# A change to a kernel

A Trainium2 kernel in raw Bass. Each change is traced through the code before it is run; then its result is given, and at the end why.

## The inputs

From the reference program:

~~~python
D_MODEL = 1024
BATCH = 1
SEQ = 512
DEPTH = 1
N_MEM = 256
D_RNN = D_MODEL
N_LRU_HEADS = 8
LRU_BLOCK = D_RNN // N_LRU_HEADS
LRU_CONV = 4
LRU_C = 8.0
D_CONV = D_MODEL
SC_CONV = 3
N_XHEADS = 4
XHEAD_DIM = D_MODEL // N_XHEADS
D_FF = 3 * D_MODEL
FFN_CONV = 3
LN_EPS = 1e-5
DN_ALPHA = (2.0 * DEPTH) ** 0.25
DN_BETA = (8.0 * DEPTH) ** -0.25
IN_SPLITS = [D_RNN, D_RNN, D_CONV, D_CONV, D_CONV, D_MODEL, D_MODEL]
IN_COLS = sum(IN_SPLITS)
kernel_name = "hawk_shortconv_gated_hybrid_deepnorm"
_drawn_inputs = setup_inputs
def setup_inputs(seed: int = 0) -> dict:
    key = jax.random.key(seed)
    ks = iter(jax.random.split(key, 40))
    def nrm(shape, scale):
        return jax.random.normal(next(ks), shape, jnp.float32) * scale
    def gain(shape):
        return 1.0 + nrm(shape, 0.02)
    L = DEPTH
    x = nrm((BATCH, SEQ, D_MODEL), 1.0)
    mem = nrm((BATCH, N_MEM, D_MODEL), 1.0)
    a_c = jax.random.uniform(next(ks), (L, D_RNN), jnp.float32, 0.9, 0.999)
    p = a_c ** (1.0 / LRU_C)
    lru_lambda = jnp.log(p) - jnp.log1p(-p)
    return {
        "x": x,
        "mem": mem,
        "w_in": nrm((L, D_MODEL, IN_COLS), D_MODEL ** -0.5),
        "lru_conv_w": nrm((L, LRU_CONV, D_RNN), LRU_CONV ** -0.5),
        "lru_conv_b": nrm((L, D_RNN), 0.02),
        "w_rgate": nrm((L, N_LRU_HEADS, LRU_BLOCK, LRU_BLOCK), LRU_BLOCK ** -0.5),
        "b_rgate": nrm((L, D_RNN), 0.02),
        "w_igate": nrm((L, N_LRU_HEADS, LRU_BLOCK, LRU_BLOCK), LRU_BLOCK ** -0.5),
        "b_igate": nrm((L, D_RNN), 0.02),
        "lru_lambda": lru_lambda,
        "w_lru_out": nrm((L, D_RNN, D_MODEL), DN_BETA * D_RNN ** -0.5),
        "sc_conv_w": nrm((L, SC_CONV, D_CONV), SC_CONV ** -0.5),
        "w_sc_out": nrm((L, D_CONV, D_MODEL), DN_BETA * D_CONV ** -0.5),
        "b_merge": nrm((L, 2, D_MODEL), 0.02),
        "w_mix_out": nrm((L, D_MODEL, D_MODEL), DN_BETA * D_MODEL ** -0.5),
        "ln1_g": gain((L, D_MODEL)),
        "ln1_b": nrm((L, D_MODEL), 0.02),
        "w_q": nrm((L, D_MODEL, D_MODEL), D_MODEL ** -0.5),
        "w_k": nrm((L, D_MODEL, D_MODEL), D_MODEL ** -0.5),
        "w_v": nrm((L, D_MODEL, D_MODEL), DN_BETA * D_MODEL ** -0.5),
        "w_xo": nrm((L, D_MODEL, D_MODEL), DN_BETA * D_MODEL ** -0.5),
        "ln2_g": gain((L, D_MODEL)),
        "ln2_b": nrm((L, D_MODEL), 0.02),
        "w_ffn_gate": nrm((L, D_MODEL, D_FF), D_MODEL ** -0.5),
        "w_ffn_up": nrm((L, D_MODEL, D_FF), DN_BETA * D_MODEL ** -0.5),
        "ffn_conv_w": nrm((L, FFN_CONV, D_FF), FFN_CONV ** -0.5),
        "ffn_conv_b": nrm((L, D_FF), 0.02),
        "w_ffn_down": nrm((L, D_FF, D_MODEL), DN_BETA * D_FF ** -0.5),
        "ln3_g": gain((L, D_MODEL)),
        "ln3_b": nrm((L, D_MODEL), 0.02),
    }
def setup_inputs(seed=0):
    import zlib
    import numpy as np
    out = dict(_drawn_inputs(seed))
    spreads = {}
    factors = {'lru_conv_b': 28.564,
     'w_rgate': 28.24,
     'b_rgate': 64.0,
     'b_igate': 200.0,
     'lru_lambda': 23.104,
     'b_merge': 39.46,
     'ln1_g': 2.815,
     'ln1_b': 2.808,
     'ln2_g': 2.687,
     'ln2_b': 2.783,
     'ffn_conv_b': 8.0,
     'ln3_g': 20.613,
     'ln3_b': 22.031,
     'w_igate': 8.0}
    for name, (base, spread) in spreads.items():
        noise = np.random.default_rng([zlib.crc32(name.encode()), seed]).standard_normal(out[name].shape)
        drawn = base * np.exp(spread * noise) if base else spread * noise
        out[name] = __import__('jax').numpy.asarray(drawn.astype(out[name].dtype))
    for name, factor in factors.items():
        out[name] = (out[name] * factor).astype(out[name].dtype)
    return out
~~~

## The kernel

This version passes the check below. Parts that the changes do not touch are left out, as marked.

~~~python
from contextlib import ExitStack
import numpy as np
import concourse.bass as bass
from concourse import mybir
from concourse.alu_op_type import AluOpType as ALU
F32 = mybir.dt.float32
F32R = mybir.dt.float32r
ACT = mybir.ActivationFunctionType
AX = mybir.AxisListType
P = 128
S = 512
D = 1024
NM = 256
KC = D // P
ST = S // P
NH = 4
HD = D // NH
FF = 3 * D
SEG = 4
NSEG = FF // P // SEG
TW = 1024
RAW = 4
HALF = D // 2
ALPHA = 2.0 ** 0.25
EPS = 1e-5
GELU_C = 0.7978845608028654
GELU_A = 0.044715
# ... lines 28 to 31 left out
N_MIX = N_L4 + KC
N_MEM = N_MIX + KC
N_K = N_MEM + 4
N_Q = N_K + KC
N_V = N_Q + KC
N_XO = N_V + KC
N_FFN = N_XO + KC
SEG_TILES = 3 * SEG
N_ALL = N_FFN + NSEG * SEG_TILES
# ... lines 41 to 43 left out
T_K = T_L4 + KC
T_Q = T_K + KC
T_FFN = T_Q + KC
G_V = 8
G_XO = 12
G_FFN = 20
C_CW, C_CB, C_BR, C_BI, C_LAM, C_SW, C_BM, C_FF = 0, 32, 40, 48, 56, 64, 88, 104
C_ALL = C_FF + NSEG * 16
D_HBR, D_HBI, D_HBM, D_C4, D_NC4 = 0, 8, 16, 32, 40
def build(nc, xt, xtok, memt, stream, gates, params, lnrows, out):
    with ExitStack() as ctx:
        def sb(name, shape, dt=F32):
            return ctx.enter_context(nc.sbuf_tensor(name, shape, dt))
        def sem(name):
            return ctx.enter_context(nc.semaphore(name))
# ... lines 59 to 66 left out
        par = sb("par", [P, C_ALL])
        der = sb("der", [P, 48])
# ... lines 69 to 74 left out
        with nc.sbuf_tensor("side1", [P, KC, S], F32) as side1:
# ... lines 76 to 78 left out
        with ExitStack() as region:
            def t1(name, shape=(P, S), dt=F32):
                return region.enter_context(nc.sbuf_tensor(name, list(shape), dt))
# ... lines 82 to 93 left out
            hst = t1("hst")
            setup = t1("setup", (P, 64))
        with ExitStack() as region:
            side2 = region.enter_context(nc.sbuf_tensor("side2", [P, KC, S], F32))
            cc = region.enter_context(nc.sbuf_tensor("cc", [P, S], F32))
            prod = region.enter_context(nc.sbuf_tensor("prod", [P, S], F32))
            cv = region.enter_context(nc.sbuf_tensor("cv", [P, S], F32))
            sco = region.enter_context(nc.sbuf_tensor("sco", [P, S], F32))
        with ExitStack() as region:
            m_hi = region.enter_context(nc.sbuf_tensor("m_hi", [P, KC, NM], F32R))
            m_lo = region.enter_context(nc.sbuf_tensor("m_lo", [P, KC, NM], F32R))
            with nc.sbuf_tensor("rows1", [P, 2, D], F32) as rows1:
                pass
            probs = region.enter_context(nc.sbuf_tensor("probs", [P, 2, D], F32))
        with ExitStack() as region:
            rows2 = region.enter_context(nc.sbuf_tensor("rows2", [P, 2, D], F32))
            rows3 = region.enter_context(nc.sbuf_tensor("rows3", [P, 2, D], F32))
            cg = region.enter_context(nc.sbuf_tensor("cg", [P, S], F32))
            fg = region.enter_context(nc.sbuf_tensor("fg", [P, S], F32))
            hf = region.enter_context(nc.sbuf_tensor("hf", [P, S], F32))
        ps = ctx.enter_context(nc.psum_tensor("ps", [P, 8, 512], F32))
        raw_loaded = [sem(f"raw_loaded{i}") for i in range(RAW)]
        par_loaded = sem("par_loaded")
        x_loaded = sem("x_loaded")
        rows_loaded = sem("rows_loaded")
        out_stored = sem("out_stored")
        hi_ready = sem("hi_ready")
        lo_ready = sem("lo_ready")
        tile_done = sem("tile_done")
        group_done = sem("group_done")
        head_loaded = sem("head_loaded")
        head_hi = sem("head_hi")
        head_lo = sem("head_lo")
        ident_ready = sem("ident_ready")
        prep = sem("prep")
        prep_exp = sem("prep_exp")
        one_ready = sem("one_ready")
        conv0_ready = sem("conv0_ready")
        taps = sem("taps")
        u_ready = sem("u_ready")
        uhi_ready = sem("uhi_ready")
        ulo_ready = sem("ulo_ready")
        gsq_ready = sem("gsq_ready")
        gp1_ready = sem("gp1_ready")
        gp2_ready = sem("gp2_ready")
        gth_ready = sem("gth_ready")
        ge_ready = sem("ge_ready")
        glru_ready = sem("glru_ready")
        ri_ready = sem("ri_ready")
        guard_ready = sem("guard_ready")
# ... lines 144 to 198 left out
        A_MERGED, A_Q, A_ATT = KC, 2 * KC, 3 * KC
        B_LN1, B_P, B_LN2 = 2 * ST, 4 * ST, 6 * ST
        def bank2(b):
            return ps[:, b:b + 2, :].rearrange("p b (k c) -> p (b k) c", c=P)
        K_BANK = (0, 1, 6, 7)
        K_AND_TURNS = (("k", 0), ("k", 1), ("k", 2), ("turn", 0), ("k", 3), ("turn", 1), ("k", 4), ("turn", 2),
                       ("k", 5), ("turn", 3), ("k", 6), ("k", 7))
        TURN_BANK = (2, 4, 2, 4)
        S_BANK = (2, 4, 0, 4)
        V_BANK = (6, 7, 2, 3)
        XO_BANK = (0, 1, 4, 5)
# ... lines 210 to 213 left out
            def load(n, slot, src, width=TW, reuse=True):
                if reuse:
                    sp.wait_ge(lo_ready, n - RAW + 1)
                sp.dma_start(raw[:, slot, 0:width], src).then_inc(raw_loaded[slot], 16)
# ... lines 218 to 249 left out
        def _(pe):
            mm = nc.tensor.matmul
            def three(o, lhs, rhs, first, last):
                mm(o, lhs[0], rhs[0], start=first, stop=False)
                mm(o, lhs[0], rhs[1], start=False, stop=False)
                return mm(o, lhs[1], rhs[0], start=False, stop=last)
            def wcol(slot, k, width=P):
                w = slice(k * width, (k + 1) * width)
                return w_hi[:, slot, w], w_lo[:, slot, w]
            def act_of(hi, lo, k, cols=slice(0, S)):
                return hi[:, k, cols], lo[:, k, cols]
            def column_part(slot, bank, hi, lo, cols, k_wait=None, ks=range(KC)):
                for k in ks:
                    if k_wait:
                        k_wait(k)
                    last = three(ps[:, bank, cols], wcol(slot, k), act_of(hi, lo, k, cols), k == 0, k == KC - 1)
                return last
            def column_tile(slot, n, bank, hi, lo, width=S, k_wait=None):
                pe.wait_ge(lo_ready, n + 1)
                column_part(slot, bank, hi, lo, slice(0, width), k_wait).then_inc(tile_done, 1)
            pe.wait_ge(ident_ready, 2)
            for _ in range(WARM):
                mm(ps[:, 7, 0:P], ident[:, :], ident[:, :], start=True, stop=True)
            def lru_gates(c, first):
                if not first:
                    pe.wait_ge(glru_ready, c)
                pe.wait_ge(lo_ready, 4 * c + N_L1 + 4)
                before = KC - 1 if first else 2
                column_part(3, 2, a_hi, a_lo, slice(0, S), ks=range(before))
                pe.wait_ge(ulo_ready, c + 1)
                if not first:
                    pe.wait_ge(ri_ready, 2 * c)
                for g in range(2):
                    last = three(ps[:, 4 + g, :], wcol(2, g), (u_hi[:, :], u_lo[:, :]), True, True)
                last.then_inc(tile_done, 1)
                column_part(3, 2, a_hi, a_lo, slice(0, S), ks=range(before, KC)).then_inc(tile_done, 1)
            HEAD_WAITS = {0: (head_lo, 2), 1: (lo_ready, 1), 2: (lo_ready, 3), 4: (lo_ready, 4), 6: (lo_ready, 5)}
            def head_wait(k):
                if k in HEAD_WAITS:
                    pe.wait_ge(*HEAD_WAITS[k])
            column_part(0, 0, a_hi, a_lo, slice(0, S), head_wait).then_inc(tile_done, 1)
            column_tile(1, 5, 1, a_hi, a_lo)
            lru_gates(0, True)
            with pe.Fori(1, KC) as c:
                pe.wait_ge(u_ready, c)
                column_tile(0, 4 * c + N_L1, 0, a_hi, a_lo)
                pe.wait_ge(ge_ready, c)
                column_tile(1, 4 * c + N_L1 + 1, 1, a_hi, a_lo)
                lru_gates(c, False)
            pe.wait_ge(u_ready, KC)
            pe.wait_ge(ge_ready, KC)
            pe.wait_ge(glru_ready, KC)
            for d in range(LRU_AHEAD):
                pe.wait_ge(lo_ready, N_L2 + d + 1)
                column_part(d, d, b_hi, b_lo, slice(0, S), (lambda k: pe.wait_ge(ghlo_ready, k + 1)) if d == 0 else None,
                            range(KC - 1))
            pe.wait_ge(ghlo_ready, KC)
            for d in range(LRU_AHEAD):
                column_part(d, d, b_hi, b_lo, slice(0, S), ks=range(KC - 1, KC)).then_inc(tile_done, 1)
            pe.wait_ge(ri_ready, 2 * KC)
            for d in range(LRU_AHEAD, KC):
                column_tile(d, N_L2 + d, d, b_hi, b_lo)
            def sc_chunk(c, first):
                for p, read in enumerate((cc_ready, prod_ready, sco_ready, gsc_ready)):
                    if first:
                        pe.wait_ge(ylru_read, p + 1)
                    else:
                        pe.wait_ge(read, c)
                    column_tile(p, 4 * c + N_L3 + p, p, a_hi, a_lo)
            sc_chunk(0, True)
            with pe.Fori(1, KC) as c:
                sc_chunk(c, False)
            for d in range(KC):
# ... lines 323 to 326 left out
                column_tile(d, N_L4 + d, (d + 4) % 8, b_hi, b_lo,
                            k_wait=(lambda k: pe.wait_ge(sclo_ready, k + 1)) if d == 0 else None)
            def row_group(slots, n0, bank, hi, lo, cols, k_wait=None):
                for k in range(KC):
                    if k % 2 == 0 and n0 is not None:
                        pe.wait_ge(lo_ready, n0 + k // 2 + 1)
                    if k_wait:
                        k_wait(k)
                    last = three(ps[:, bank, :], act_of(hi, lo, k, cols),
                                 wcol(slots + k // 2, k % 2, HALF), k == 0, k == KC - 1)
                last.then_inc(group_done, 1)
            def turn(src, dst_bank, ks=range(KC)):
                o = bank2(dst_bank)
                for k in ks:
                    last = nc.tensor.transpose(o[:, k, :], src[:, k * P:(k + 1) * P], ident[:, :])
                return last
            for h in range(2):
                for t in range(ST):
                    pe.wait_ge(ysc_read, (5 if h == 0 else 1) + t)
                    row_group(4 * h, N_MIX + 4 * h if t == 0 else None, 4 * h + t, a_hi, a_lo,
                              slice(t * P, (t + 1) * P),
                              k_wait=(lambda k: pe.wait_ge(alo_ready, k + 1)) if h == t == 0 else None)
            for what, j in K_AND_TURNS:
                if what == "k":
# ... lines 351 to 369 left out
            def scores(t):
                if t == ST - 1:
                    pe.wait_ge(blo_ready, B_LN1 + 4)
                o = ps[:, S_BANK[t]:S_BANK[t] + 2, :].rearrange("p b (h m) -> p (b h) m", m=NM)
                for h in range(NH):
                    for j in range(2):
                        k = 2 * h + j
                        kt = slice(k * NM, (k + 1) * NM)
                        last = three(o[:, h, :], act_of(a_hi, a_lo, k, slice(t * P, (t + 1) * P)),
                                     (kv_hi[:, kt], kv_lo[:, kt]), j == 0, j == 1)
                last.then_inc(scores_done, 1)
            def v_group(g):
                h, m = g // 2, g % 2
                if g < 2:
                    pe.wait_ge(klo_ready, 7 + g)
                else:
                    pe.wait_ge(blo_ready, B_LN1 + 2)
                row_group(4 * h, N_V + 4 * h if m == 0 else None, V_BANK[g], m_hi, m_lo,
                          slice(m * P, (m + 1) * P))
            def turn_probs(t):
                pe.wait_ge(probs_ready, t + 1)
                turn(probs[:, t % 2, :], S_BANK[t]).then_inc(probs_turned, 1)
# ... lines 392 to 406 left out
            for g in range(KC):
                if g < 4:
                    pe.wait_ge(vlo_ready, max(2, g + 1))
                else:
                    pe.wait_ge(alo_ready, A_Q + g - 3)
# ... lines 412 to 417 left out
            def xo_group(h, t):
                if h == 1:
                    pe.wait_ge(alo_ready, A_Q + 5 + t)
                row_group(4 * h, N_XO + 4 * h if t == 0 else None, (V_BANK if h else XO_BANK)[t], a_hi, a_lo,
                          slice(t * P, (t + 1) * P),
                          k_wait=(lambda k: pe.wait_ge(alo_ready, A_Q + k + 1)) if h == t == 0 else None)
            def turn_ln2(t):
                if t < ST - 1:
                    pe.wait_ge(pre_ready, 2 * ST + (2, 4, ST + 2)[t])
                else:
                    pe.wait_ge(blo_ready, B_P + 4)
                pe.wait_ge(y_ready, ST + t + 1 + (t == ST - 1))
                turn(resid[:, t, :], LN2_BANK[t]).then_inc(turned, 1)
# ... lines 431 to 439 left out
            UP_N = (0, 1, 2, 3, 5, 6, 8, 9)
            DOWN_N = (4, 7, 10, 11)
            def ffn_pair(q, j, first):
                if not (first and j < 2):
                    pe.wait_ge(cg_ready, 4 * q + j - 1)
                column_tile((2 * j) % 4, 12 * q + N_FFN + UP_N[2 * j], j % 2, b_hi, b_lo)
                if not (first and j < 2):
                    pe.wait_ge(hf_ready, 4 * q + j - 1)
                column_tile((2 * j + 1) % 4, 12 * q + N_FFN + UP_N[2 * j + 1], 2 + j % 2, b_hi, b_lo)
            def ffn_first_pair():
                pe.wait_ge(blo_ready, B_P + 4)
                pe.wait_ge(lo_ready, N_FFN + 2)
                column_part(0, 0, b_hi, b_lo, slice(0, 2 * P))
                pe.wait_ge(pre_ready, 3 * ST + 3)
                column_part(1, 2, b_hi, b_lo, slice(0, 2 * P))
                turn_ln2(3)
                pe.wait_ge(blo_ready, B_P + 6)
                column_part(0, 0, b_hi, b_lo, slice(2 * P, 3 * P))
                pe.wait_ge(blo_ready, B_LN2)
                column_part(0, 0, b_hi, b_lo, slice(3 * P, S)).then_inc(tile_done, 1)
                column_part(1, 2, b_hi, b_lo, slice(2 * P, S)).then_inc(tile_done, 1)
            def down(q, g, j):
                t, h = g // 2, g % 2
                return three(ps[:, 4 + g % 4, :], act_of(a_hi, a_lo, j, slice(t * P, (t + 1) * P)),
                             wcol(4 + j, h, HALF), j == 0, j == SEG - 1)
            def ffn_segment(q, first):
                for j in range(SEG):
                    if first and j == 0:
# ... lines 468 to 471 left out
                for g in range(2):
                    if not first:
                        pe.wait_ge(acc_ready, 8 * q + g - 3)
                    for j in range(SEG - 1):
# ... lines 476 to 481 left out
                for g in range(2, 2 * ST):
                    if not (first and g < 4):
                        pe.wait_ge(acc_ready, 8 * q + g - 3)
                    for j in range(SEG):
# ... lines 486 to 491 left out
        def _(act):
            fn = nc.scalar.activation
            def split_hi(n, rslot, dst, free=None, width=TW):
                if free:
                    act.wait_ge(free[0], free[1])
                act.wait_ge(raw_loaded[rslot], 16 * (n // RAW) + 16 if isinstance(n, int) else 4 * (n - rslot) + 16)
                fn(dst, raw[:, rslot, 0:width], ACT.Copy).then_inc(hi_ready, 1)
            def w_split(n, rslot, slot, free=None, width=TW):
                split_hi(n, rslot, w_hi[:, slot, 0:width], free, width)
            def col(base, c):
                return par[:, base:base + KC][:, bass.ds(c, 1)]
            def dcol(base, c):
                return der[:, base:base + KC][:, bass.ds(c, 1)]
            def x_part(i):
                return a_hi[:, 2 * i:2 * i + 2, :].rearrange("p k s -> p (k s)")
            act.dma_start(par[:, :], params).then_inc(par_loaded, 16)
            act.wait_ge(head_loaded, 32)
            fn(a_hi[:, 0, :], raw[:, 0, 0:HALF], ACT.Copy).then_inc(head_hi, 1)
            fn(w_hi[:, 0, 0:HALF], raw[:, 1, 0:HALF], ACT.Copy).then_inc(head_hi, 1)
            act.wait_ge(raw_loaded[0], 16)
            fn(a_hi[:, 1, :], raw[:, 0, HALF:TW], ACT.Copy).then_inc(hi_ready, 1)
            act.wait_ge(raw_loaded[1], 16)
            fn(w_hi[:, 0, HALF:TW], raw[:, 1, HALF:TW], ACT.Copy).then_inc(hi_ready, 1)
            split_hi(2, 2, x_part(1))
            split_hi(3, 3, x_part(2))
            split_hi(4, 0, x_part(3))
            w_split(5, 1, 1)
            w_split(6, 2, 2, width=2 * P)
            def lru_decay(c):
                act.wait_ge(guard_ready, c + 1)
                fn(dec[:, :], t_r[:, :], ACT.Exp, scale=dcol(D_NC4, c), bias=dcol(D_NC4, c)).then_inc(dec_ready, 1)
                fn(mult[:, 1:S], t_r[:, 1:S], ACT.Tanh, scale=dcol(D_C4, c), bias=dcol(D_C4, c)).then_inc(th_ready, 1)
            def lru_sqrt(c):
                act.wait_ge(m2_ready, c + 1)
                fn(mult[:, 1:S], mult[:, 1:S], ACT.Sqrt).then_inc(mult_ready, 1)
            def lru_conv0(c, first):
                if not first:
                    act.wait_ge(iu_ready, c)
                act.wait_ge(tile_done, 4 * c + 1)
                fn(u[:, :], ps[:, 0, :], ACT.Identity, scale=col(C_CW, c), bias=col(C_CB, c)).then_inc(conv0_ready, 1)
            def lru_out_hi(c):
                act.wait_ge(gh_ready, c + 1)
                fn(b_hi[:, c, :], hst[:, :], ACT.Copy).then_inc(ghhi_ready, 1)
            def lru_chunk(c, first, last):
                w_split(4 * c + N_L1 + 3, 3, 3, None if first else (tile_done, 4 * c))
                if first:
                    act.wait_ge(par_loaded, 16)
                else:
                    lru_out_hi(c - 1)
                lru_conv0(c, first)
                if first:
                    act.wait_ge(prep, 3)
                    fn(setup[:, 16:24], setup[:, 8:16], ACT.Exp).then_inc(prep_exp, 1)
                w_split(4 * c + N_L1 + 4, 0, 0, (tile_done, 4 * c + 1))
                act.wait_ge(u_ready, c + 1)
                fn(u_hi[:, :], u[:, :], ACT.Copy).then_inc(uhi_ready, 1)
                act.wait_ge(tile_done, 4 * c + 2)
                fn(gpoly[:, :], ps[:, 1, :], ACT.Square).then_inc(gsq_ready, 1)
                w_split(4 * c + N_L1 + 5, 1, 1, (tile_done, 4 * c + 2))
                act.wait_ge(gp2_ready, c + 1)
                fn(gth[:, :], gpoly[:, :], ACT.Tanh, scale=GELU_C).then_inc(gth_ready, 1)
                if first:
                    act.wait_ge(prep, PREP_STEPS)
                act.wait_ge(tile_done, 4 * c + 3)
                fn(t_r[:, :], ps[:, 4, :], ACT.Tanh, scale=0.5, bias=dcol(D_HBR, c)).then_inc(ri_ready, 1)
                fn(t_i[:, :], ps[:, 5, :], ACT.Tanh, scale=0.5, bias=dcol(D_HBI, c)).then_inc(ri_ready, 1)
                lru_decay(c)
                w_split(4 * c + N_L1 + 6, 2, 2, (tile_done, 4 * c + 3), TW if last else 2 * P)
                lru_sqrt(c)
                act.wait_ge(tile_done, 4 * c + 4)
                fn(side1[:, c, :], ps[:, 2, :], ACT.Tanh, scale=0.5, bias=dcol(D_HBM, c)).then_inc(glru_ready, 1)
            lru_chunk(0, True, False)
            with act.Fori(1, KC - 1) as c:
                lru_chunk(c, False, False)
            lru_chunk(KC - 1, False, True)
            w_split(N_L2 + 3, 3, 3, (tile_done, T_L2))
            lru_out_hi(KC - 1)
            for d in range(1, KC):
                n = N_L2 + d + 3
                if d + 3 < KC:
                    w_split(n, n % 4, d + 3)
                else:
                    w_split(n, n % 4, d + 3 - KC, (tile_done, T_L2 + d + 3 - KC + 1))
            def sc_chunk(c, first):
                t = 4 * c + T_L3
                w_split(4 * c + N_L3 + 3, 3, 3, (tile_done, t if not first else T_L2 + 4))
                if not first:
                    act.wait_ge(prod_ready, c)
                act.wait_ge(tile_done, t + 1)
# ... lines 581 to 588 left out
                act.wait_ge(tile_done, t + 4)
                fn(side2[:, c, :], ps[:, 3, :], ACT.Tanh, scale=0.5, bias=dcol(D_HBM + 8, c)).then_inc(gsc_ready, 1)
            sc_chunk(0, True)
            with act.Fori(1, KC) as c:
# ... lines 593 to 609 left out
            def ln_sqrt(i):
                act.wait_ge(var_ready, i + 1)
                t = i % ST
                fn(rstd[:, t, 1:2], rstd[:, t, 0:1], ACT.Sqrt).then_inc(rstd_ready, 1)
# ... lines 614 to 618 left out
            def turned_hi(bank, t, half):
                fn(b_hi[:, 4 * half:4 * half + 4, t * P:(t + 1) * P],
                   bank2(bank)[:, 4 * half:4 * half + 4, :], ACT.Copy).then_inc(bhi_ready, 1)
# ... lines 622 to 640 left out
            def exps(t):
                act.wait_ge(negmax_ready, t + 1)
                if t >= 2:
                    act.wait_ge(probs_turned, t - 1)
                o = ps[:, S_BANK[t]:S_BANK[t] + 2, :].rearrange("p b (h m) -> p (b h) m", m=NM)
                for h in range(NH):
                    fn(probs[:, t % 2, h * NM:(h + 1) * NM], o[:, h, :], ACT.Exp, scale=HD ** -0.5,
                       bias=mx[:, t % 2, h:h + 1], accum_out=sums[:, t % 2, h:h + 1]).then_inc(exp_ready, 1)
            def probs_hi(t):
                act.wait_ge(probs_turned, t + 1)
                for half in range(2):
                    turned_hi(S_BANK[t], t, half)
            def v_hi(g):
                h, m = g // 2, g % 2
                act.wait_ge(group_done, G_V + g + 1)
                fn(kv_hi[:, m * D + h * HALF:m * D + (h + 1) * HALF], ps[:, V_BANK[g], :],
                   ACT.Copy).then_inc(vhi_ready, 1)
# ... lines 658 to 689 left out
            def ln2_hi(t):
                act.wait_ge(turned, ST + t + 1)
                for half in range(2):
                    turned_hi(LN2_BANK[t], t, half)
# ... lines 694 to 699 left out
            def ffn_segment(q, last):
                n, t = 12 * q + N_FFN, 8 * q + T_FFN
                def prm(i):
                    return par[:, bass.ds(16 * q + (C_FF + i), 1)]
                def conv0(j):
                    act.wait_ge(tile_done, t + 2 * j + 1)
                    fn(cg[:, :], ps[:, j % 2, :], ACT.Identity, scale=prm(j), bias=prm(12 + j)).then_inc(cg0_ready, 1)
                def gelu(j):
                    act.wait_ge(cg_ready, 4 * q + j + 1)
                    fn(fg[:, :], cg[:, :], ACT.Gelu_apprx_tanh).then_inc(fg_ready, 1)
                def h_hi(j):
                    act.wait_ge(hf_ready, 4 * q + j + 1)
                    fn(a_hi[:, j, :], hf[:, :], ACT.Copy).then_inc(hhi_ready, 1)
# ... lines 713 to 731 left out
                h_hi(3)
                if not last:
                    for p in range(4):
                        w_split(n + 12 + p, p, p, (tile_done, t + 5 + p))
# ... lines 736 to 741 left out
        def _(dve):
            v = nc.vector
            def split_lo(n, rslot, hi, lo, width=TW):
                dve.wait_ge(hi_ready, n + 1)
                v.tensor_tensor(lo, raw[:, rslot, 0:width], hi.bitcast(F32), ALU.subtract).then_inc(lo_ready, 1)
            def w_split(n, rslot, slot, width=TW):
                split_lo(n, rslot, w_hi[:, slot, 0:width], w_lo[:, slot, 0:width], width)
            def col(base, c):
                return par[:, base:base + KC][:, bass.ds(c, 1)]
            def x_split(n, rslot, i):
                hi, lo = (z[:, 2 * i:2 * i + 2, :].rearrange("p k s -> p (k s)") for z in (a_hi, a_lo))
                split_lo(n, rslot, hi, lo)
            def prep_steps():
                neg, nabs, z, den, rec, s, s2, pl = (setup[:, 8 * i:8 * i + 8] for i in range(8))
                lam = par[:, C_LAM:C_LAM + 8]
                yield lambda: v.tensor_scalar(neg, lam, -1.0, None, ALU.mult)
                yield lambda: v.tensor_tensor(nabs, lam, neg, ALU.min)
                yield lambda: v.tensor_scalar(neg, neg, 0.0, None, ALU.max)
                yield lambda: v.tensor_scalar(den, z, 2.0, None, ALU.add)
                yield lambda: v.reciprocal(rec, den)
                yield lambda: v.tensor_tensor(s, z, rec, ALU.mult)
                yield lambda: v.tensor_tensor(s2, s, s, ALU.mult)
                yield lambda: v.tensor_scalar(pl, s2, 1.0 / 17, None, ALU.mult)
                for m in (15, 13, 11, 9, 7, 5, 3):
                    yield lambda m=m: v.scalar_tensor_tensor(pl, pl, 1.0 / m, s2, ALU.add, ALU.mult)
                yield lambda: v.scalar_tensor_tensor(pl, pl, 1.0, s, ALU.add, ALU.mult)
                yield lambda: v.scalar_tensor_tensor(pl, pl, 2.0, neg, ALU.mult, ALU.add)
                yield lambda: v.tensor_scalar(der[:, D_C4:D_C4 + 8], pl, 4.0, None, ALU.mult)
                yield lambda: v.tensor_scalar(der[:, D_NC4:D_NC4 + 8], pl, -4.0, None, ALU.mult)
                yield lambda: v.tensor_scalar(der[:, D_HBR:D_HBR + 16], par[:, C_BR:C_BR + 16], 0.5, None, ALU.mult)
                yield lambda: v.tensor_scalar(der[:, D_HBM:D_HBM + 16], par[:, C_BM:C_BM + 16], 0.5, None, ALU.mult)
            dve.wait_ge(head_hi, 1)
            v.tensor_tensor(a_lo[:, 0, :], raw[:, 0, 0:HALF], a_hi[:, 0, :].bitcast(F32), ALU.subtract).then_inc(head_lo, 1)
            dve.wait_ge(head_hi, 2)
            v.tensor_tensor(w_lo[:, 0, 0:HALF], raw[:, 1, 0:HALF], w_hi[:, 0, 0:HALF].bitcast(F32),
                            ALU.subtract).then_inc(head_lo, 1)
            dve.wait_ge(hi_ready, 1)
            v.tensor_tensor(a_lo[:, 1, :], raw[:, 0, HALF:TW], a_hi[:, 1, :].bitcast(F32), ALU.subtract).then_inc(lo_ready, 1)
            dve.wait_ge(hi_ready, 2)
            v.tensor_tensor(w_lo[:, 0, HALF:TW], raw[:, 1, HALF:TW], w_hi[:, 0, HALF:TW].bitcast(F32),
                            ALU.subtract).then_inc(lo_ready, 1)
            x_split(2, 2, 1)
            x_split(3, 3, 2)
            x_split(4, 0, 3)
            w_split(5, 1, 1)
            w_split(6, 2, 2, 2 * P)
            v.memset(mult[:, 0:1], 1.0).then_inc(one_ready, 1)
            prep_list = list(prep_steps())
            def prepare(lo, hi):
                for i in range(lo, hi):
                    if i:
                        dve.wait_ge(prep, i)
                    if i == 3:
                        dve.wait_ge(prep_exp, 1)
                    prep_list[i]().then_inc(prep, 1)
            dve.wait_ge(par_loaded, 16)
            prepare(0, 3)
            def lru_m2(c):
                dve.wait_ge(decsq_ready, c + 1)
                dve.wait_ge(th_ready, c + 1)
                v.scalar_tensor_tensor(mult[:, 1:S], decsq[:, 1:S], 1.0, mult[:, 1:S], ALU.add, ALU.mult).then_inc(m2_ready, 1)
            def lru_scan(c):
                dve.wait_ge(mult_ready, c + 1)
                v.tensor_tensor(binp[:, :], binp[:, :], mult[:, :], ALU.mult).then_inc(b_ready, 1)
                dve.wait_ge(b_ready, c + 1)
                v.tensor_tensor_scan(hst[:, :], dec[:, :], binp[:, :], 0.0, ALU.mult, ALU.add).then_inc(h_ready, 1)
                dve.wait_ge(h_ready, c + 1)
                v.scalar_tensor_tensor(hst[:, :], ge[:, :], 0.25, hst[:, :], ALU.mult, ALU.mult).then_inc(gh_ready, 1)
            def lru_out_lo(c):
                dve.wait_ge(ghhi_ready, c + 1)
                v.tensor_tensor(b_lo[:, c, :], hst[:, :], b_hi[:, c, :].bitcast(F32), ALU.subtract).then_inc(ghlo_ready, 1)
            def lru_taps(c):
                dve.wait_ge(conv0_ready, c + 1)
                for k in range(1, 4):
                    if k > 1:
                        dve.wait_ge(taps, 2 * c + k - 1)
                    tap = v.scalar_tensor_tensor(u[:, k:S], ps[:, 0, 0:S - k], col(C_CW + 8 * k, c), u[:, k:S],
                                                 ALU.mult, ALU.add)
                    tap.then_inc(taps if k < 3 else u_ready, 1)
            def lru_chunk(c, first, last):
                w_split(4 * c + N_L1 + 3, 3, 3)
                if not first:
                    lru_out_lo(c - 1)
                lru_taps(c)
                w_split(4 * c + N_L1 + 4, 0, 0)
                dve.wait_ge(uhi_ready, c + 1)
                v.tensor_tensor(u_lo[:, :], u[:, :], u_hi[:, :].bitcast(F32), ALU.subtract).then_inc(ulo_ready, 1)
                if first:
                    prepare(3, PREP_STEPS)
                dve.wait_ge(gsq_ready, c + 1)
                v.tensor_scalar(gpoly[:, :], gpoly[:, :], GELU_A, 1.0, ALU.mult, ALU.add).then_inc(gp1_ready, 1)
                dve.wait_ge(gp1_ready, c + 1)
                v.tensor_tensor(gpoly[:, :], gpoly[:, :], ps[:, 1, :], ALU.mult).then_inc(gp2_ready, 1)
                w_split(4 * c + N_L1 + 5, 1, 1)
                dve.wait_ge(gth_ready, c + 1)
                v.scalar_tensor_tensor(ge[:, :], gth[:, :], 1.0, ps[:, 1, :], ALU.add, ALU.mult).then_inc(ge_ready, 1)
                dve.wait_ge(ri_ready, 2 * c + 1)
                v.tensor_scalar(t_r[:, :], t_r[:, :], -1.0, None, ALU.max).then_inc(guard_ready, 1)
                dve.wait_ge(ri_ready, 2 * c + 2)
                v.scalar_tensor_tensor(binp[:, :], t_i[:, :], 1.0, u[:, :], ALU.add, ALU.mult).then_inc(iu_ready, 1)
                w_split(4 * c + N_L1 + 6, 2, 2, TW if last else 2 * P)
                lru_m2(c)
                dve.wait_ge(iu_ready, c + 1)
                lru_scan(c)
# ... lines 846 to 850 left out
            w_split(N_L2 + 3, 3, 3)
            lru_out_lo(KC - 1)
            for d in range(KC):
                if d:
                    n = N_L2 + d + 3
                    w_split(n, n % 4, (d + 3) % 8)
                dve.wait_ge(tile_done, T_L2 + d + 1)
                dve.wait_ge(glru_ready, KC)
                v.scalar_tensor_tensor(side1[:, d, :], side1[:, d, :], 1.0, ps[:, d, :], ALU.add,
                                       ALU.mult).then_inc(ylru_read, 1)
            def sc_chunk(c):
# ... lines 862 to 867 left out
                v.scalar_tensor_tensor(cv[:, 1:S], prod[:, 0:S - 1], col(C_SW + 8, c), cv[:, 1:S], ALU.mult,
                                       ALU.add).then_inc(sctap, 1)
                dve.wait_ge(sctap, c + 1)
                v.scalar_tensor_tensor(cv[:, 2:S], prod[:, 0:S - 2], col(C_SW + 16, c), cv[:, 2:S], ALU.mult,
                                       ALU.add).then_inc(cv_ready, 1)
                w_split(4 * c + N_L3 + 5, 1, 1)
                dve.wait_ge(cv_ready, c + 1)
# ... lines 875 to 883 left out
            for d in range(KC):
# ... lines 885 to 890 left out
                dve.wait_ge(ysc_read, d + 1)
                v.tensor_tensor(buf[:, :], buf[:, :], side1[:, d, :], ALU.add).then_inc(merged_ready, 1)
                n = N_L4 + d + 3
                w_split(n, n % 4, (d + 3) % 8)
# ... lines 895 to 897 left out
            steps = [0]
            def step(ins):
                ins.then_inc(ln, 1)
                steps[0] += 1
                dve.wait_ge(ln, steps[0])
            pres = [0]
            def pre(t, h, bank, group, scale):
                cols = slice(h * HALF, (h + 1) * HALF)
                dve.wait_ge(group_done, group + 1)
                v.scalar_tensor_tensor(resid[:, t, cols], resid[:, t, cols], scale, ps[:, bank, :], ALU.mult,
                                       ALU.add).then_inc(pre_ready, 1)
                pres[0] += 1
                dve.wait_ge(pre_ready, pres[0])
                step(v.bn_stats(stats[:, t, h, :], resid[:, t, cols]))
            def layer_norm(i, t, rows, halves):
                step(v.bn_aggr(mv[:, t, :], stats[:, t, :, :].rearrange("p h s -> p (h s)")))
                step(v.tensor_scalar(rstd[:, t, 0:1], mv[:, t, 1:2], EPS, None, ALU.add))
                v.reciprocal(rstd[:, t, 0:1], rstd[:, t, 0:1]).then_inc(var_ready, 1)
                parts = [slice(h * D // halves, (h + 1) * D // halves) for h in range(halves)]
                for cols in parts:
# ... lines 918 to 921 left out
                for cols in parts:
                    v.scalar_tensor_tensor(resid[:, t, cols], resid[:, t, cols], rstd[:, t, 1:2], rows[:, 1, cols],
                                           ALU.mult, ALU.add).then_inc(y_ready, 1)
            def turned_lo(bank, t, half, count):
                dve.wait_ge(bhi_ready, count)
                v.tensor_tensor(b_lo[:, 4 * half:4 * half + 4, t * P:(t + 1) * P],
                                bank2(bank)[:, 4 * half:4 * half + 4, :],
                                b_hi[:, 4 * half:4 * half + 4, t * P:(t + 1) * P].bitcast(F32),
                                ALU.subtract).then_inc(blo_ready, 1)
# ... lines 931 to 964 left out
            def row_max(t):
                dve.wait_ge(scores_done, t + 1)
                if t >= 2:
                    dve.wait_ge(exp_ready, NH * (t - 1))
                o = ps[:, S_BANK[t]:S_BANK[t] + 2, :].rearrange("p b (h m) -> p (b h) m", m=NM)
                v.tensor_reduce(mx[:, t % 2, :], o, AX.X, ALU.max).then_inc(max_ready, 1)
                dve.wait_ge(max_ready, t + 1)
                v.tensor_scalar(mx[:, t % 2, :], mx[:, t % 2, :], -(HD ** -0.5), None, ALU.mult).then_inc(negmax_ready, 1)
            def normalise(t):
                dve.wait_ge(exp_ready, NH * (t + 1))
                v.reciprocal(sums[:, t % 2, :], sums[:, t % 2, :]).then_inc(rsum_ready, 1)
                dve.wait_ge(rsum_ready, t + 1)
                for h in range(NH):
                    cols = slice(h * NM, (h + 1) * NM)
                    last = v.tensor_scalar(probs[:, t % 2, cols], probs[:, t % 2, cols], sums[:, t % 2, h:h + 1],
                                           None, ALU.mult)
                last.then_inc(probs_ready, 1)
            def v_lo(g):
                h, m = g // 2, g % 2
                cols = slice(m * D + h * HALF, m * D + (h + 1) * HALF)
                dve.wait_ge(vhi_ready, g + 1)
                v.tensor_tensor(kv_lo[:, cols], ps[:, V_BANK[g], :], kv_hi[:, cols].bitcast(F32),
                                ALU.subtract).then_inc(vlo_ready, 1)
            def probs_lo(t):
                for half in range(2):
                    turned_lo(S_BANK[t], t, half, B_LN1 + 2 * t + half + 1)
# ... lines 991 to 1021 left out
            def ln2_lo(t):
                for half in range(2):
                    turned_lo(LN2_BANK[t], t, half, B_P + 2 * t + half + 1)
# ... lines 1025 to 1035 left out
            def ffn_segment(q, last):
                n, t = 12 * q + N_FFN, 8 * q + T_FFN
                def prm(i):
                    return par[:, bass.ds(16 * q + (C_FF + i), 1)]
                def conv(j):
                    dve.wait_ge(cg0_ready, 4 * q + j + 1)
                    v.scalar_tensor_tensor(cg[:, 1:S], ps[:, j % 2, 0:S - 1], prm(4 + j), cg[:, 1:S], ALU.mult,
                                           ALU.add).then_inc(cgtap, 1)
                    dve.wait_ge(cgtap, 4 * q + j + 1)
                    v.scalar_tensor_tensor(cg[:, 2:S], ps[:, j % 2, 0:S - 2], prm(8 + j), cg[:, 2:S], ALU.mult,
                                           ALU.add).then_inc(cg_ready, 1)
                def product(j):
                    dve.wait_ge(fg_ready, 4 * q + j + 1)
                    dve.wait_ge(tile_done, t + 2 * j + 2)
                    v.tensor_tensor(hf[:, :], fg[:, :], ps[:, 2 + j % 2, :], ALU.mult).then_inc(hf_ready, 1)
                def h_lo(j):
                    dve.wait_ge(hhi_ready, 4 * q + j + 1)
                    v.tensor_tensor(a_lo[:, j, :], hf[:, :], a_hi[:, j, :].bitcast(F32), ALU.subtract).then_inc(hlo_ready, 1)
                def accumulate(g):
                    tt, cols = g // 2, slice((g % 2) * HALF, (g % 2 + 1) * HALF)
                    dve.wait_ge(group_done, 8 * q + (G_FFN + g + 1))
                    v.tensor_tensor(resid[:, tt, cols], resid[:, tt, cols], ps[:, 4 + g % 4, :],
                                    ALU.add).then_inc(acc_ready, 1)
                w_split(n + 4, 0, 4)
                conv(0)
# ... lines 1061 to 1077 left out
                h_lo(3)
                if not last:
                    for g in range(8):
                        accumulate(g)
                        if g < 4:
                            w_split(n + 12 + g, g, g)
                else:
                    for tt in range(ST):
                        for h in range(2):
                            g = 2 * tt + h
                            accumulate(g)
                            dve.wait_ge(acc_ready, 8 * q + g + 1)
                            step(v.bn_stats(stats[:, tt, h, :], resid[:, tt, h * HALF:(h + 1) * HALF]))
                        layer_norm(2 * ST + tt, tt, rows3, 2)
            dve.wait_ge(scaled, ST)
            with dve.Fori(0, NSEG - 1) as q:
                ffn_segment(q, False)
            ffn_segment(NSEG - 1, True)
        @block.gpsimd
        def _(pool):
            nc.gpsimd.memset(ident[:, :], 0.0).then_inc(ident_ready, 1)
            pool.wait_ge(ident_ready, 1)
            nc.gpsimd.affine_select(out=ident[:, :], in_=ident[:, :], compare_op=ALU.not_equal, fill=1.0,
                                    base=0, pattern=[[-1, P]], channel_multiplier=1).then_inc(ident_ready, 1)
            with pool.Fori(0, KC) as c:
                pool.wait_ge(dec_ready, c + 1)
                nc.gpsimd.tensor_tensor(decsq[:, :], dec[:, :], dec[:, :], ALU.mult).then_inc(decsq_ready, 1)
            for t in range(ST):
                pool.wait_ge(turned, ST + t + 1)
                nc.gpsimd.tensor_scalar(resid[:, t, :], resid[:, t, :], ALPHA, 1.0, ALU.mult,
                                        ALU.mult).then_inc(scaled, 1)
PREP_STEPS = 21
LRU_AHEAD = 3
WARM = 12
def column_tiles(w, chunks):
    return [w[:, c * P:(c + 1) * P].reshape(KC, P, P).transpose(1, 0, 2).reshape(P, TW) for c in chunks]
def row_tiles(w):
    return [w[256 * j:256 * (j + 1), h * HALF:(h + 1) * HALF].reshape(2, P, HALF).transpose(1, 0, 2).reshape(P, TW)
            for h in range(2) for j in range(4)]
def lay_out(i):
    a = {k: np.asarray(x) for k, x in i.items()}
    w_in = a["w_in"][0]
    tiles = []
    for c in range(KC):
        tiles += column_tiles(w_in, [8 + c, c, 40 + c])
# ... lines 1123 to 1136 left out
    def chan(x):
        return x.reshape(-1, KC, P).transpose(2, 0, 1).reshape(P, -1)
    ffn = np.concatenate([a["ffn_conv_w"][0], a["ffn_conv_b"]], 0)
    ffn = ffn.reshape(4, NSEG, SEG, P).transpose(3, 1, 0, 2).reshape(P, -1)
    par = np.concatenate([chan(a["lru_conv_w"][0]), chan(a["lru_conv_b"]), chan(a["b_rgate"]), chan(a["b_igate"]),
                          chan(a["lru_lambda"]), chan(a["sc_conv_w"][0]), chan(a["b_merge"][0]), ffn], 1)
    x, mem = a["x"][0], a["mem"][0]
    return {
# ... lines 1145 to 1148 left out
        "gates": np.concatenate([a["w_rgate"][0], a["w_igate"][0]], 2),
        "params": par,
        "lnrows": np.concatenate([a[n] for n in ("ln1_g", "ln1_b", "ln2_g", "ln2_b", "ln3_g", "ln3_b")], 0),
    }
def kernel(**inputs):
    import concourse.bacc as bacc
    from concourse.bass_utils import run_bass_kernel_spmd
    nc = bacc.Bacc("TRN2", target_bir_lowering=False, num_devices=1)
    arrays = {f"in_{k}": np.ascontiguousarray(x) for k, x in lay_out(inputs).items()}
    args = [nc.dram_tensor(k, x.shape, mybir.dt.from_np(x.dtype), kind="ExternalInput").ap()
            for k, x in arrays.items()]
    out = nc.dram_tensor("out", (S, D), F32, kind="ExternalOutput").ap()
    build(nc, *args, out)
    r = run_bass_kernel_spmd(nc, [arrays], core_ids=[0])
    return r.results[0]["out"].reshape(1, S, D)
~~~

## The check

Each version is built for the chip and then run in the instruction-level simulator with its race detector on. The run must end, and the outputs must be finite and agree with the reference within bounds. A version can fail by a data race, a semaphore race, a deadlock, NaN or inf, wrong values, a read of memory that it has not written, or a refusal by the build. The simulator fills memory that was never written with NaN and refuses most reads of bytes that still belong to an earlier tile. The race detector takes semaphore waits and drains, with what follows from them, as order. Queue order serves between TensorE's matmuls and transposes, except in the row-tile case below; on another engine it does not order a compute instruction's write after an earlier compute instruction's read, whatever the distance. It also counts as data races, when nothing orders them, two engines on one PSUM bank and 32-partition quadrant, reads included; two matmuls from different row tiles of one tiling mode into one bank and quadrant; and two Pool instructions in which different Q7 cores both read or both write the same 16 partitions, the cores being counted from each operand's start partition. A wait on an engine's compute instruction covers its earlier compute instructions. Most reads of SBUF or PSUM bytes last written under another tensor's name are refused, padding included.

## Change 1, to the kernel above

~~~diff
--- before.py
+++ after.py
@@ -126,6 +126,8 @@
         head_lo = sem("head_lo")
         ident_ready = sem("ident_ready")
         prep = sem("prep")
+        prep_abs = sem("prep_abs")
+        prep_rec = sem("prep_rec")
         prep_exp = sem("prep_exp")
         one_ready = sem("one_ready")
         conv0_ready = sem("conv0_ready")
@@ -296,16 +298,15 @@
                 pe.wait_ge(ge_ready, c)
                 column_tile(1, 4 * c + N_L1 + 1, 1, a_hi, a_lo)
                 lru_gates(c, False)
-            pe.wait_ge(u_ready, KC)
-            pe.wait_ge(ge_ready, KC)
-            pe.wait_ge(glru_ready, KC)
             for d in range(LRU_AHEAD):
+                pe.wait_ge((u_ready, ge_ready)[d], KC)
                 pe.wait_ge(lo_ready, N_L2 + d + 1)
                 column_part(d, d, b_hi, b_lo, slice(0, S), (lambda k: pe.wait_ge(ghlo_ready, k + 1)) if d == 0 else None,
                             range(KC - 1))
             pe.wait_ge(ghlo_ready, KC)
             for d in range(LRU_AHEAD):
                 column_part(d, d, b_hi, b_lo, slice(0, S), ks=range(KC - 1, KC)).then_inc(tile_done, 1)
+            pe.wait_ge(glru_ready, KC)
             pe.wait_ge(ri_ready, 2 * KC)
             for d in range(LRU_AHEAD, KC):
                 column_tile(d, N_L2 + d, d, b_hi, b_lo)
@@ -513,6 +514,8 @@
             act.wait_ge(raw_loaded[1], 16)
             fn(w_hi[:, 0, HALF:TW], raw[:, 1, HALF:TW], ACT.Copy).then_inc(hi_ready, 1)
             split_hi(2, 2, x_part(1))
+            act.wait_ge(prep_abs, 2)
+            fn(setup[:, 16:24], setup[:, 8:16], ACT.Exp).then_inc(prep_exp, 1)
             split_hi(3, 3, x_part(2))
             split_hi(4, 0, x_part(3))
             w_split(5, 1, 1)
@@ -536,15 +539,12 @@
                 w_split(4 * c + N_L1 + 3, 3, 3, None if first else (tile_done, 4 * c))
                 if first:
                     act.wait_ge(par_loaded, 16)
-                else:
-                    lru_out_hi(c - 1)
                 lru_conv0(c, first)
-                if first:
-                    act.wait_ge(prep, 3)
-                    fn(setup[:, 16:24], setup[:, 8:16], ACT.Exp).then_inc(prep_exp, 1)
                 w_split(4 * c + N_L1 + 4, 0, 0, (tile_done, 4 * c + 1))
                 act.wait_ge(u_ready, c + 1)
                 fn(u_hi[:, :], u[:, :], ACT.Copy).then_inc(uhi_ready, 1)
+                if not first:
+                    lru_out_hi(c - 1)
                 act.wait_ge(tile_done, 4 * c + 2)
                 fn(gpoly[:, :], ps[:, 1, :], ACT.Square).then_inc(gsq_ready, 1)
                 w_split(4 * c + N_L1 + 5, 1, 1, (tile_done, 4 * c + 2))
@@ -751,25 +751,6 @@
             def x_split(n, rslot, i):
                 hi, lo = (z[:, 2 * i:2 * i + 2, :].rearrange("p k s -> p (k s)") for z in (a_hi, a_lo))
                 split_lo(n, rslot, hi, lo)
-            def prep_steps():
-                neg, nabs, z, den, rec, s, s2, pl = (setup[:, 8 * i:8 * i + 8] for i in range(8))
-                lam = par[:, C_LAM:C_LAM + 8]
-                yield lambda: v.tensor_scalar(neg, lam, -1.0, None, ALU.mult)
-                yield lambda: v.tensor_tensor(nabs, lam, neg, ALU.min)
-                yield lambda: v.tensor_scalar(neg, neg, 0.0, None, ALU.max)
-                yield lambda: v.tensor_scalar(den, z, 2.0, None, ALU.add)
-                yield lambda: v.reciprocal(rec, den)
-                yield lambda: v.tensor_tensor(s, z, rec, ALU.mult)
-                yield lambda: v.tensor_tensor(s2, s, s, ALU.mult)
-                yield lambda: v.tensor_scalar(pl, s2, 1.0 / 17, None, ALU.mult)
-                for m in (15, 13, 11, 9, 7, 5, 3):
-                    yield lambda m=m: v.scalar_tensor_tensor(pl, pl, 1.0 / m, s2, ALU.add, ALU.mult)
-                yield lambda: v.scalar_tensor_tensor(pl, pl, 1.0, s, ALU.add, ALU.mult)
-                yield lambda: v.scalar_tensor_tensor(pl, pl, 2.0, neg, ALU.mult, ALU.add)
-                yield lambda: v.tensor_scalar(der[:, D_C4:D_C4 + 8], pl, 4.0, None, ALU.mult)
-                yield lambda: v.tensor_scalar(der[:, D_NC4:D_NC4 + 8], pl, -4.0, None, ALU.mult)
-                yield lambda: v.tensor_scalar(der[:, D_HBR:D_HBR + 16], par[:, C_BR:C_BR + 16], 0.5, None, ALU.mult)
-                yield lambda: v.tensor_scalar(der[:, D_HBM:D_HBM + 16], par[:, C_BM:C_BM + 16], 0.5, None, ALU.mult)
             dve.wait_ge(head_hi, 1)
             v.tensor_tensor(a_lo[:, 0, :], raw[:, 0, 0:HALF], a_hi[:, 0, :].bitcast(F32), ALU.subtract).then_inc(head_lo, 1)
             dve.wait_ge(head_hi, 2)
@@ -780,22 +761,21 @@
             dve.wait_ge(hi_ready, 2)
             v.tensor_tensor(w_lo[:, 0, HALF:TW], raw[:, 1, HALF:TW], w_hi[:, 0, HALF:TW].bitcast(F32),
                             ALU.subtract).then_inc(lo_ready, 1)
+            neg, nabs, lam = setup[:, 0:8], setup[:, 8:16], par[:, C_LAM:C_LAM + 8]
+            dve.wait_ge(par_loaded, 16)
+            v.tensor_scalar(neg, lam, -1.0, None, ALU.mult).then_inc(prep_abs, 1)
+            dve.wait_ge(prep_abs, 1)
+            v.tensor_tensor(nabs, lam, neg, ALU.min).then_inc(prep_abs, 1)
+            dve.wait_ge(prep_abs, 2)
+            v.tensor_scalar(neg, neg, 0.0, None, ALU.max).then_inc(prep_abs, 1)
             x_split(2, 2, 1)
+            dve.wait_ge(prep, 1)
+            v.reciprocal(setup[:, 32:40], setup[:, 24:32]).then_inc(prep_rec, 1)
             x_split(3, 3, 2)
             x_split(4, 0, 3)
             w_split(5, 1, 1)
             w_split(6, 2, 2, 2 * P)
             v.memset(mult[:, 0:1], 1.0).then_inc(one_ready, 1)
-            prep_list = list(prep_steps())
-            def prepare(lo, hi):
-                for i in range(lo, hi):
-                    if i:
-                        dve.wait_ge(prep, i)
-                    if i == 3:
-                        dve.wait_ge(prep_exp, 1)
-                    prep_list[i]().then_inc(prep, 1)
-            dve.wait_ge(par_loaded, 16)
-            prepare(0, 3)
             def lru_m2(c):
                 dve.wait_ge(decsq_ready, c + 1)
                 dve.wait_ge(th_ready, c + 1)
@@ -820,14 +800,12 @@
                     tap.then_inc(taps if k < 3 else u_ready, 1)
             def lru_chunk(c, first, last):
                 w_split(4 * c + N_L1 + 3, 3, 3)
-                if not first:
-                    lru_out_lo(c - 1)
                 lru_taps(c)
                 w_split(4 * c + N_L1 + 4, 0, 0)
                 dve.wait_ge(uhi_ready, c + 1)
                 v.tensor_tensor(u_lo[:, :], u[:, :], u_hi[:, :].bitcast(F32), ALU.subtract).then_inc(ulo_ready, 1)
-                if first:
-                    prepare(3, PREP_STEPS)
+                if not first:
+                    lru_out_lo(c - 1)
                 dve.wait_ge(gsq_ready, c + 1)
                 v.tensor_scalar(gpoly[:, :], gpoly[:, :], GELU_A, 1.0, ALU.mult, ALU.add).then_inc(gp1_ready, 1)
                 dve.wait_ge(gp1_ready, c + 1)
@@ -1099,6 +1077,32 @@
             pool.wait_ge(ident_ready, 1)
             nc.gpsimd.affine_select(out=ident[:, :], in_=ident[:, :], compare_op=ALU.not_equal, fill=1.0,
                                     base=0, pattern=[[-1, P]], channel_multiplier=1).then_inc(ident_ready, 1)
+            g = nc.gpsimd
+            neg, _, z, den, rec, s, s2, pl = (setup[:, 8 * i:8 * i + 8] for i in range(8))
+            steps = [0]
+            def step(ins):
+                ins.then_inc(prep, 1)
+                steps[0] += 1
+                pool.wait_ge(prep, steps[0])
+            pool.wait_ge(par_loaded, 16)
+            pool.wait_ge(prep_exp, 1)
+            step(g.tensor_scalar(den, z, 2.0, None, ALU.add))
+            pool.wait_ge(prep_rec, 1)
+            step(g.tensor_tensor(s, z, rec, ALU.mult))
+            step(g.tensor_tensor(s2, s, s, ALU.mult))
+            step(g.tensor_scalar(pl, s2, 1.0 / 17, 1.0 / 15, ALU.mult, ALU.add))
+            for m in (13, 11, 9, 7, 5, 3, 1):
+                step(g.tensor_tensor(pl, pl, s2, ALU.mult))
+                step(g.tensor_scalar(pl, pl, 1.0 / m, None, ALU.add))
+            step(g.tensor_tensor(pl, pl, s, ALU.mult))
+            step(g.tensor_scalar(pl, pl, 2.0, None, ALU.mult))
+            pool.wait_ge(prep_abs, 3)
+            step(g.tensor_tensor(pl, pl, neg, ALU.add))
+            step(g.tensor_scalar(der[:, D_C4:D_C4 + 8], pl, 4.0, None, ALU.mult))
+            step(g.tensor_scalar(der[:, D_NC4:D_NC4 + 8], pl, -4.0, None, ALU.mult))
+            step(g.tensor_scalar(der[:, D_HBR:D_HBR + 16], par[:, C_BR:C_BR + 16], 0.5, None, ALU.mult))
+            step(g.tensor_scalar(der[:, D_HBM:D_HBM + 16], par[:, C_BM:C_BM + 16], 0.5, None, ALU.mult))
+            assert steps[0] == PREP_STEPS
             with pool.Fori(0, KC) as c:
                 pool.wait_ge(dec_ready, c + 1)
                 nc.gpsimd.tensor_tensor(decsq[:, :], dec[:, :], dec[:, :], ALU.mult).then_inc(decsq_ready, 1)
@@ -1106,8 +1110,8 @@
                 pool.wait_ge(turned, ST + t + 1)
                 nc.gpsimd.tensor_scalar(resid[:, t, :], resid[:, t, :], ALPHA, 1.0, ALU.mult,
                                         ALU.mult).then_inc(scaled, 1)
-PREP_STEPS = 21
-LRU_AHEAD = 3
+PREP_STEPS = 25
+LRU_AHEAD = 2
 WARM = 12
 def column_tiles(w, chunks):
     return [w[:, c * P:(c + 1) * P].reshape(KC, P, P).transpose(1, 0, 2).reshape(P, TW) for c in chunks]
~~~

### Trace

1. Hunks in order.
 - Semaphores `prep_abs` and `prep_rec` are added.
 - PE: the three waits before the `LRU_AHEAD` loop go. Inside it comes `(u_ready, ge_ready)[d]` at KC, and `glru_ready` is waited later, before bank 2.
 - ACT head: the Exp from `setup[:, 8:16]` to `setup[:, 16:24]` moves between `split_hi(2, ...)` and `split_hi(3, ...)`, behind `prep_abs` 2.
 - ACT `lru_chunk`: the old Exp goes, and `lru_out_hi(c - 1)` moves behind the `u_hi` copy.
 - DVE: `prep_steps` and `prepare` go. Three ops write `neg` and `nabs` on `prep_abs`, one reciprocal goes on `prep_rec`, and `lru_out_lo(c - 1)` moves behind `u_lo`.
 - Pool: the rest of the softplus and the four `der` writes, on `prep`.
 - Constants: `PREP_STEPS` 25, `LRU_AHEAD` 2.

2. Count of `prep`. Pool steps: den 1, s 2, s2 3, first pl 4, seven values of m with two steps each give 18, times s 19, times 2 20, plus neg 21, C4 22, NC4 23, HBR 24, HBM 25. `assert steps[0] == PREP_STEPS` holds, and ACT's `act.wait_ge(prep, PREP_STEPS)` waits for the last `der` write. Only Pool increments `prep`, one step at a time, so no other increment can meet a wait.

3. Who writes `setup` before each read? DVE writes columns 0:8 (`prep_abs` 1), then after a wait columns 8:16 (2), then after a wait rewrites 0:8 (3). ACT reads 8:16 behind `prep_abs` 2 and writes 16:24. Pool waits `prep_exp` 1 and writes 24:32. DVE waits `prep` 1, reads 24:32, writes 32:40. Pool waits `prep_rec` 1 and reads 16:24 and 32:40. Columns 40:48, 48:56 and 56:64 are Pool's own, each step waited. `neg` is read behind `prep_abs` 3, hence in its clamped form. Every byte has a writer under the name `setup`. `lam` and the `par` columns are read behind `par_loaded` 16 on both DVE and Pool.

4. Can the head deadlock? ACT stops at `prep_abs` 2 after `split_hi(2)`. DVE reaches those ops after `hi_ready` 2, which ACT gave earlier, and after `par_loaded`, whose DMA is ACT's first instruction. DVE then does `x_split(2)` on `hi_ready` 3, given before ACT's stop. DVE stops at `prep` 1, Pool at `prep_exp` 1, and ACT gives it after `prep_abs` 2. Pool's stop at `prep_rec` is met by DVE after `prep` 1. The chain has no cycle. Pool's `ident` ops come before all of it, so PE's warm-up is not held.

5. Is the arithmetic kept? Old: pl = s2/17, then (pl + 1/m)·s2 for m from 15 to 3, then (pl + 1)·s, then 2·pl + neg. New: s2/17 + 1/15, then times s2 plus 1/m for 13 to 1, which ends at 1 + s2/3 + ...; then times s, times 2, plus neg. It is the same polynomial, up to rounding. With `lru_lambda` scaled by 23.104, z is practically 0, den is 2, and pl is 0, finite, as with the old order.

6. Are the Pool operands legal? All are fp32 SBUF at partition 0, with no PSUM. All 128 partitions split alike over the Q7 cores. The skill page "GPSIMD Engine Reference" warns that consecutive Pool instructions are no barrier between cores; each core here works on its own partitions, and `step` waits on each completion besides. `tensor_scalar` with `None` for the second scalar is new on this engine; the Trainium skill does not say that Pool refuses it, and DVE uses the same builder form.

7. Which waits left with `prepare`? On DVE, `prep` waits covered the memset of `mult[:, 0:1]`. Its first reader is `lru_scan(0)`. Before it DVE waits `taps` 1, `gp1_ready` 1 and `b_ready`; `gp1_ready` 1 comes from a DVE instruction after the memset and precedes the read. `par_loaded` moved earlier, so the taps' `col` reads stay covered.

8. `hst` across chunks. DVE chunk c-1 ends with `gh_ready` c. In chunk c, `lru_out_hi(c - 1)` waits `gh_ready` c, and DVE's `lru_out_lo(c - 1)` waits `ghhi_ready` c. The next write of `hst` is the scan of chunk c. ACT's read is covered by that `ghhi_ready` wait. DVE's own read needs a wait because queue order does not serve: `dve.wait_ge(gp1_ready, c + 1)` waits on a later DVE instruction and covers it. c=1, a middle c=4 and c=7 behave alike. At the end `lru_out_hi(KC-1)` and `lru_out_lo(KC-1)` give `ghhi_ready` and `ghlo_ready` 8.

9. Did ACT lean on the earlier `gh_ready` wait at the chunk start? `lru_conv0(c)` writes `u`: its readers `u_hi` (c-1), `u_lo` (c-1) and binp (c-1) are covered by `iu_ready` c, since DVE had waited `uhi_ready` c. The `u_hi` rewrite waits `tile_done` 4c+1 and `u_ready` c+1, past PE's gates of c-1 and DVE's `u_lo`. `w_split` into slot 0 waits `tile_done` 4c+1. `gpoly`, `t_r`, `dec` and `mult` are written after the moved call anyway, and `guard_ready` c+1 covers DVE's scan of c-1; Pool's `dec` read is covered because DVE waited `decsq_ready` c.

10. Does the move close a cycle in chunk c? ACT: conv0 needs `iu_ready` c and `tile_done` 4c+1; PE's tile needs `u_ready` c. DVE's taps follow conv0, ACT's `u_hi` follows `u_ready` c+1, and DVE's `u_lo` follows `uhi_ready`. ACT's `lru_out_hi` needs `gh_ready` c, already given by DVE in c-1. `gsq_ready` follows `tile_done` 4c+2, for which PE needs only `ge_ready` c. Nothing waits backwards.

11. PE's bank hand-over. Bank 0 is read by conv0 and three taps; `u_ready` 8 comes with the last tap of chunk 7, conv0 before it. Bank 1 is read by Square, gp2 and ge; `ge_ready` 8 is the last, with `gsq_ready` waited before. Bank 2 is read by the ACT Tanh on `glru_ready`. With `LRU_AHEAD` 2 the early loop writes banks 0 and 1 only; bank 2 comes with `column_tile(2, ...)`, behind `glru_ready` 8. Banks 4 and 5 stay behind `ri_ready` 16. ACT and DVE may read other banks meanwhile, which the skill page "PSUM — Partial Sum Buffer" allows: collision is per bank and quadrant.

12. Operands of the early parts: d=0 waits `ghlo_ready` k+1 for k = 0..6; 7 arrives in chunk 7. d=1 has no `k_wait` but follows d=0's waits on the same queue. k=7 follows `ghlo_ready` 8. Weights: `lo_ready` N_L2+1 and +2 come from the chunk-7 splits. Each bank gets start at k=0 and stop at k=7, with no other start in the same bank between. `tile_done` still rises in the order d = 0, 1, 2, so ACT's slot waits T_L2+1 to T_L2+3 keep their meaning. Of `tile_done`, ACT's `lru_out_hi(7)` needs only T_L2, which PE gives in `lru_gates(7)`; it also waits `gh_ready` 8.

13. `setup` bytes are not reused by a later region. Pool's last `setup` read precedes `prep` 25, which ACT waits for before the first `ri_ready`, and DVE waits for `ri_ready`. The part of `sc_chunk` that is left out does not change this.

14. Weighing: no fault was found. The riskiest new access is PE's early write of bank 1 while chunk 7 is still finishing, closed by `pe.wait_ge((u_ready, ge_ready)[d], KC)`; next is Pool's read of `rec`, closed by `pool.wait_ge(prep_rec, 1)`. What remains is the Pool form with `None`. The forecast is that the version passes.

Verdict before the run: it passes the check (chance of passing: 88 in 100).

### Result

The version passed the check.

## Why change 1 passed

A near version was refused by the build:

~~~text
AssertionError: tensor_tensor on nc.gpsimd: min with in0 dt.float32, in1 dt.float32 and out dt.float32 has no Pool-engine datapath: with a floating-point out the Pool engine runs only pow, or add, subtract and mult on floating-point inputs (neuron-cc: NCC_IBIR766 "the Pool engine only supports pow/add/subtract/mult for float TensorTensor", or NCC_IXCG966 / NCC_IXCG083 when in0 is a 32- or 64-bit integer); use nc.vector.tensor_tensor
  line 1160, in kernel: build(nc, *args, out)
  line 1066, in build: @block.gpsimd
  line 1082, in _: step(g.tensor_tensor(nabs, lam, neg, ALU.min))
~~~

From that version to this one (the hunks that bear on the fault; one other is left out):

~~~diff
--- before.py
+++ after.py
@@ -127,4 +127,5 @@
         ident_ready = sem("ident_ready")
         prep = sem("prep")
+        prep_abs = sem("prep_abs")
         prep_rec = sem("prep_rec")
         prep_exp = sem("prep_exp")
@@ -514,5 +515,5 @@
             fn(w_hi[:, 0, HALF:TW], raw[:, 1, HALF:TW], ACT.Copy).then_inc(hi_ready, 1)
             split_hi(2, 2, x_part(1))
-            act.wait_ge(prep, 3)
+            act.wait_ge(prep_abs, 2)
             fn(setup[:, 16:24], setup[:, 8:16], ACT.Exp).then_inc(prep_exp, 1)
             split_hi(3, 3, x_part(2))
@@ -761,6 +762,13 @@
             v.tensor_tensor(w_lo[:, 0, HALF:TW], raw[:, 1, HALF:TW], w_hi[:, 0, HALF:TW].bitcast(F32),
                             ALU.subtract).then_inc(lo_ready, 1)
+            neg, nabs, lam = setup[:, 0:8], setup[:, 8:16], par[:, C_LAM:C_LAM + 8]
+            dve.wait_ge(par_loaded, 16)
+            v.tensor_scalar(neg, lam, -1.0, None, ALU.mult).then_inc(prep_abs, 1)
+            dve.wait_ge(prep_abs, 1)
+            v.tensor_tensor(nabs, lam, neg, ALU.min).then_inc(prep_abs, 1)
+            dve.wait_ge(prep_abs, 2)
+            v.tensor_scalar(neg, neg, 0.0, None, ALU.max).then_inc(prep_abs, 1)
             x_split(2, 2, 1)
-            dve.wait_ge(prep, 4)
+            dve.wait_ge(prep, 1)
             v.reciprocal(setup[:, 32:40], setup[:, 24:32]).then_inc(prep_rec, 1)
             x_split(3, 3, 2)
@@ -1079,7 +1086,4 @@
                 pool.wait_ge(prep, steps[0])
             pool.wait_ge(par_loaded, 16)
-            step(g.tensor_scalar(neg, lam, -1.0, None, ALU.mult))
-            step(g.tensor_tensor(nabs, lam, neg, ALU.min))
-            step(g.tensor_scalar(neg, neg, 0.0, None, ALU.max))
             pool.wait_ge(prep_exp, 1)
             step(g.tensor_scalar(den, z, 2.0, None, ALU.add))
@@ -1093,4 +1097,5 @@
             step(g.tensor_tensor(pl, pl, s, ALU.mult))
             step(g.tensor_scalar(pl, pl, 2.0, None, ALU.mult))
+            pool.wait_ge(prep_abs, 3)
             step(g.tensor_tensor(pl, pl, neg, ALU.add))
             step(g.tensor_scalar(der[:, D_C4:D_C4 + 8], pl, 4.0, None, ALU.mult))
@@ -1106,5 +1111,5 @@
                 nc.gpsimd.tensor_scalar(resid[:, t, :], resid[:, t, :], ALPHA, 1.0, ALU.mult,
                                         ALU.mult).then_inc(scaled, 1)
-PREP_STEPS = 28
+PREP_STEPS = 25
 LRU_AHEAD = 2
 WARM = 12
~~~

The place most open to a break is the choice of engine for the softplus preparation, which this change takes largely off DVE. The rule comes from the near version's message: with a floating-point output, a Pool `tensor_tensor` runs only pow, or add, subtract and mult on floating-point inputs. That version had `step(g.tensor_tensor(nabs, lam, neg, ALU.min))`, and the build stopped there.

The passing version keeps `v.tensor_tensor(nabs, lam, neg, ALU.min).then_inc(prep_abs, 1)` on DVE. Every Pool `tensor_tensor` left is ALU.mult or ALU.add. The clamp `v.tensor_scalar(neg, neg, 0.0, None, ALU.max)` is on DVE as well; whether Pool would take it was not run, since the build stopped on the line before it.

The split needs a hand-over. `act.wait_ge(prep_abs, 2)` orders the Exp after `nabs`, and `pool.wait_ge(prep_abs, 3)` orders the final add after the clamp. `dve.wait_ge(prep, 1)` guards the reciprocal's input. Three Pool steps left, so `PREP_STEPS` goes from 28 to 25, and the assertion holds.

The early matmuls stay safe because banks 0 and 1 wait on `(u_ready, ge_ready)[d]` at KC, and bank 2 waits on `glru_ready`. The simulator pass says nothing certain about the chip.

The trace in hindsight. Steps 3, 8 and 11 carried the forecast: the `setup` hand-overs, the cover for `hst`, and the bank waits. Step 6 checked memory, dtype and the `None` scalar but never each ALU operation against Pool, which is what the near version broke; the result settles that the build takes the `None` form.

Step 7 is false in "Before it DVE waits `taps` 1, `gp1_ready` 1 and `b_ready`": the first reader of `mult[:, 0:1]` itself increments `b_ready`, whose wait comes after it. Step 10 is false in "PE needs only `ge_ready` c": `column_tile` also waits for `lo_ready` at 4c + N_L1 + 2, which chunk c-1 supplies. Step 12 rests on the left-out values of N_L2 and T_L2.

To carry over. When elementwise work moves from DVE to Pool, check the ALU operation of each moved instruction as well as its dtype and memory: a floating-point Pool `tensor_tensor` with min is refused. Then check the semaphore hand-over for each operation that stays behind.
